# A change to a kernel

A Trainium2 kernel in raw Bass. Each change is traced through the code before it is run; then its result is given, and at the end why.

## The inputs

From the reference program:

~~~python
D_MODEL = 1024
BATCH = 1
SEQ = 1024
DEPTH = 1
GLA_HEADS = 4
GLA_DK = 64
GLA_DV = 128
GLA_RANK = 16
GLA_TAU = 16.0
GLA_CHUNK = 16
DIFF_HEADS = 4
DIFF_DH = 64
DIFF_DV = 2 * DIFF_DH
Q_BLOCK = 128
ALIBI_MAX_BIAS = 8.0
D_FF = 2816
EPS = 1e-6
N_BRANCH = 2
N_MOD = 9
GLA_KW = GLA_HEADS * GLA_DK
GLA_VW = GLA_HEADS * GLA_DV
DIFF_QW = DIFF_HEADS * 2 * DIFF_DH
DIFF_VW = DIFF_HEADS * DIFF_DV
IN_SIZES = (GLA_KW, GLA_KW, GLA_VW, GLA_VW, GLA_RANK, DIFF_QW, DIFF_QW, DIFF_VW, N_BRANCH * D_MODEL)
IN_COLS = GLA_KW * 2 + GLA_VW * 2 + GLA_RANK + DIFF_QW * 2 + DIFF_VW + N_BRANCH * D_MODEL
kernel_name = "hybrid_gla_diffattn_macaron_adaln"
_drawn_inputs = setup_inputs
def setup_inputs(seed: int = 0) -> dict:
    key = jax.random.key(seed)
    ks = jax.random.split(key, 24)
    L, D = DEPTH, D_MODEL
    nrm = jax.random.normal
    def gain(k, n):
        return 1.0 + 0.02 * nrm(k, (L, n), jnp.float32)
    return {
        "x": nrm(ks[0], (BATCH, SEQ, D), jnp.float32),
        "c": nrm(ks[1], (BATCH, D), jnp.float32),
        "w_ada": nrm(ks[2], (L, D, N_MOD * D), jnp.float32) * (0.5 * D ** -0.5),
        "b_ada": 0.02 * nrm(ks[3], (L, N_MOD * D), jnp.float32),
        "ffn1_norm": gain(ks[4], D),
        "ffn1_w_in": nrm(ks[5], (L, D, 2 * D_FF), jnp.float32) * D ** -0.5,
        "ffn1_w_out": nrm(ks[6], (L, D_FF, D), jnp.float32) * D_FF ** -0.5,
        "mix_norm": gain(ks[7], D),
        "w_in": nrm(ks[8], (L, D, IN_COLS), jnp.float32) * D ** -0.5,
        "gla_alpha_w2": nrm(ks[9], (L, GLA_RANK, GLA_KW), jnp.float32) * GLA_RANK ** -0.5,
        "gla_alpha_b": 0.1 * nrm(ks[10], (L, GLA_KW), jnp.float32),
        "gla_head_norm": gain(ks[11], GLA_DV),
        "diff_lq1": 0.1 * nrm(ks[12], (L, DIFF_DH), jnp.float32),
        "diff_lk1": 0.1 * nrm(ks[13], (L, DIFF_DH), jnp.float32),
        "diff_lq2": 0.1 * nrm(ks[14], (L, DIFF_DH), jnp.float32),
        "diff_lk2": 0.1 * nrm(ks[15], (L, DIFF_DH), jnp.float32),
        "diff_head_norm": gain(ks[16], DIFF_DV),
        "w_branch_a": nrm(ks[17], (L, GLA_VW, D), jnp.float32) * GLA_VW ** -0.5,
        "w_branch_b": nrm(ks[18], (L, DIFF_VW, D), jnp.float32) * DIFF_VW ** -0.5,
        "w_out": nrm(ks[19], (L, D, D), jnp.float32) * D ** -0.5,
        "ffn2_norm": gain(ks[20], D),
        "ffn2_w_in": nrm(ks[21], (L, D, 2 * D_FF), jnp.float32) * D ** -0.5,
        "ffn2_w_out": nrm(ks[22], (L, D_FF, D), jnp.float32) * D_FF ** -0.5,
        "final_norm": 1.0 + 0.02 * nrm(ks[23], (D,), jnp.float32),
    }
def setup_inputs(seed=0):
    import zlib
    import numpy as np
    out = dict(_drawn_inputs(seed))
    spreads = {}
    factors = {'b_ada': 2.951,
     'ffn1_norm': 8.0,
     'mix_norm': 8.0,
     'gla_alpha_b': 8.0,
     'gla_head_norm': 23.342,
     'diff_lq1': 7.387,
     'diff_lk1': 3.125,
     'diff_lq2': 64.0,
     'diff_lk2': 6.233,
     'diff_head_norm': 64.0,
     'ffn2_norm': 30.442,
     'final_norm': 8.42}
    for name, (base, spread) in spreads.items():
        noise = np.random.default_rng([zlib.crc32(name.encode()), seed]).standard_normal(out[name].shape)
        drawn = base * np.exp(spread * noise) if base else spread * noise
        out[name] = __import__('jax').numpy.asarray(drawn.astype(out[name].dtype))
    for name, factor in factors.items():
        out[name] = (out[name] * factor).astype(out[name].dtype)
    return out
~~~

## The kernel

This version passes the check below. Parts that the changes do not touch are left out, as marked.

~~~python
import numpy as np
import concourse.bass as bass
from concourse import mybir
from contextlib import ExitStack
import itertools
F32 = mybir.dt.float32
F32R = mybir.dt.float32r
I32 = mybir.dt.int32
ALU = mybir.AluOpType
ACT = mybir.ActivationFunctionType
AX = mybir.AxisListType
P = 128
D = 1024
S = 1024
KT = D // P
TT = S // P
HALF = S // 2
# ... lines 18 to 23 left out
N_MOD = 9
SLOTS = 3
HS_SLOTS = 2 * SLOTS
TILE_HS = 7 * (FT - CLASSIC)
DOWN_STEPS = 7 * PAIRS
FFN_HS = 8 + TILE_HS + DOWN_STEPS
GLA_H, GLA_DK, GLA_DV, GLA_RANK, GLA_TAU = 4, 64, 128, 16, 16.0
DIFF_H, DIFF_DH, DIFF_DV, ALIBI = 4, 64, 128, 8.0
# ... lines 32 to 41 left out
EC = (LEVELS + 2) * P
U_GA, U_GQ, U_GK, U_GV = 0, 1, 3, 5
U_HEAD, U_BRANCH = 9, 25
U_OUT = U_BRANCH + 12
# ... lines 46 to 59 left out
H_B00, H_B10, H_T2, H_T1, H_T3, H_B11, H_T4 = range(7)
# ... lines 61 to 66 stand in the diff
                     ("final_norm", KT), ("c", KT), ("gla_head_norm", 1), ("diff_head_norm", 1)):
# ... lines 68 to 70 left out
def build_program(nc, a, out):
    ctx = ExitStack()
    with ctx:
        def sb(name, shape, dt=F32):
            return ctx.enter_context(nc.sbuf_tensor(name, shape, dt))
        def sem(name):
            return ctx.enter_context(nc.semaphore(name))
        ident = sb("ident", [P, P])
        ones = sb("ones", [P, P])
        vec = sb("vec", [P, P])
        vecT = sb("vecT", [P, P])
        mod = sb("mod", [P, N_MOD * KT])
        scale_c = sb("scale_c", [P, 3, KT])
        gate_c = sb("gate_c", [P, 2, KT])
        dsh = sb("dsh", [P, 2, 4])
        c_act = sb("c_act", [P, KT])
        eps_c = sb("eps_c", [P, 1])
        lams = sb("lams", [P, 6])
# ... lines 89 to 94 left out
        x_rs = sb("x_rs", [P, TT])
# ... lines 96 to 100 left out
        w_hi = sb("w_hi", [P, SLOTS, D], F32R)
        w_lo = sb("w_lo", [P, SLOTS, D], F32R)
        def stage():
            return ExitStack()
        def at(st_, name, shape, dt=F32):
            return st_.enter_context(nc.sbuf_tensor(name, shape, dt))
        FRONT = 18 * 1024
        with stage() as st_:
# ... lines 109 to 119 stand in the diff
            root_diag = at(st_, "root_diag", [P, TT, P])
            sq_out = at(st_, "sq_out", [P, D])
        with stage() as st_:
            at(st_, "pad_un", [P, (FRONT + 32 * 1024) // 4])
            unf = at(st_, "unf", [P, 4, 4, HALF])
# ... lines 125 to 180 left out
        rstd = [ffn_rstd, mix_rstd, ffn_rstd, ffn_rstd]
# ... lines 182 to 187 left out
        def un_place(n, hf, k):
            return (unm if n == 1 else unf)[:, hf + 2 * (k // 4), k % 4, :]
        def block_of(hf, kappa):
            if hf == 0:
                return b_low[:, kappa, 0], b_low[:, kappa, 1]
            both = t4 if kappa == 0 else b11
            return both[:, 0], both[:, 1]
        def u_place(n, hf, k):
            if n == 1:
                return u_hi[:, hf, k, :], u_lo[:, hf, k, :]
            hi, lo = block_of(hf, k // 4)
            return hi[:, k % 4, :], lo[:, k % 4, :]
# ... lines 200 to 252 left out
        ps = [ctx.enter_context(nc.psum_tensor(f"ps{i}", [P, HALF], F32)) for i in range(8)]
        def fm(name):
            return vecT[:, ROWS[name][0]:ROWS[name][1]]
# ... lines 256 to 258 left out
        vecT_ready = sem("vecT_ready")
        c_ready = sem("c_ready")
        x_in = [sem(f"x_in{j}") for j in range(TT // 2)]
        x_t = sem("x_t")
        h_act = sem("h_act")
        ada_in = [sem(f"ada_in{j}") for j in range(KT)]
        ada_used = sem("ada_used")
        quarter_in, QUARTER_BASE = ada_in[:7], (32, 32, 32, 32, 32, 32, 32)
        quarter_rest = [sem(f"quarter_rest{j}") for j in range(2)]
        block_done, BLOCK_BASE = vec_t, 1
        h_dve = sem("h_dve")
# ... lines 270 to 282 stand in the diff
        hs_ready = sem("hs_ready")
        hs_used = sem("hs_used")
        combined = sem("combined")
        classic_done = sem("classic_done")
# ... lines 287 to 293 left out
        ada_sum = sem("ada_sum")
        mod_ready = sem("mod_ready")
        scale_ready = sem("scale_ready")
# ... lines 297 to 305 left out
        rstd_ready = sem("rstd_ready")
        un_ready = sem("un_ready")
        uhi_ready = sem("uhi_ready")
        un2_ready = sem("un2_ready")
        ulo_dve = sem("ulo_dve")
        ulo_pool = sem("ulo_pool")
# ... lines 312 to 381 left out
        lam_s = sem("lam_s")
        lam_ps = sem("lam_ps")
        lam_e = sem("lam_e")
# ... lines 385 to 397 left out
        gate_kept = sem("gate_kept")
# ... lines 399 to 405 stand in the diff
        o_dve = sem("o_dve")
        diag_ready = sem("diag_ready")
        o_stored = sem("o_stored")
        block = ctx.enter_context(nc.Block())
# ... lines 410 to 459 left out
        X_BANK = (0, 1, 4, 5)
        GAIN_BANK = (5, 6, 7, 4)
        Z_BANK = (2, 3, 6, 7)
        def x_copied(engine, i):
            if i < TT and i % 2:
# ... lines 465 to 473 stand in the diff
                   [(hf, k) for hf in range(2) for k in range(LATE, KT)], by_product]
# ... lines 475 to 482 left out
        def add_count(n, hf, k):
            return (n - 1) * 2 * (KT - 1) + added(n).index((hf, k)) + 1
        def ms_bank(n, hf):
            if n == 1:
# ... lines 487 to 497 stand in the diff
            return min(HALF, (i + 1) * P - cc * HALF)
        def half(hf):
            return slice(hf * HALF, (hf + 1) * HALF)
        def tile(t):
            return slice(t * P, (t + 1) * P)
# ... lines 503 to 509 left out
        def k_products(eng, t, c, levels):
            for l in levels:
# ... lines 512 to 521 stand in the diff
            return ada_acc
        def tile_hs(f, t):
            return f * FFN_HS + 8 + 7 * (t - CLASSIC)
# ... lines 525 to 561 left out
        def weight_sum(engine, f, n, odd):
# ... lines 563 to 576 left out
            elif which == Q_S1:
                engine.tensor_tensor(q2, q2, q3, ALU.add).then_inc(done, 1)
            else:
                engine.wait_ge(done, sum_count(f, Q_S2, k))
# ... lines 581 to 587 stand in the diff
            j = n % 4
# ... lines 589 to 661 left out
        def narrow(w, part=0):
# ... lines 663 to 677 left out
        def _(sp):
# ... lines 679 to 692 left out
            def gate_col(f, slot, t, freed):
                ffn_columns(f, slot, bass.ds(t * P, P), freed)
            def up_col(f, slot, t, freed):
                ffn_columns(f, slot, bass.ds(D_FF + t * P, P), freed)
# ... lines 697 to 703 stand in the diff
            def hidden_out(f, t):
# ... lines 705 to 717 left out
            def down(f):
# ... lines 719 to 741 left out
                for i in range(10, DOWN_STEPS):
                    hidden_in(f, i)
                    if i == 12:
# ... lines 745 to 754 stand in the diff
                    sp.wait_ge(half_used, i - 1)
                k, c = q // 2, q % 2
                sp.dma_start(ada_half[:, c, :], a["w_ada"][0][k * P:(k + 1) * P, bass.ds(m * D + c * HALF, HALF)]
# ... lines 758 to 766 stand in the diff
# ... lines 767 to 785 left out
            for t in range(TT):
                sp.dma_start(x_tile[t], a["x"][0][t * P:(t + 1) * P, :]).then_inc(x_in[t // 2], 16)
                if t == 3:
                    for name, (r0, r1) in ROWS.items():
                        src = a[name] if name in ("final_norm",) else a[name][0]
# ... lines 791 to 799 stand in the diff
                columns(u, w, slice(c, c + P))
# ... lines 801 to 891 left out
        def _(pool):
# ... lines 893 to 948 left out
            def classic_low(f, c):
                pool.wait_ge(hs_high, 8 * f + 2 * c + 2)
                slot_low(c % SLOTS).then_inc(hs_ready, 2)
# ... lines 952 to 955 left out
            def adds(n, first=0, last=2 * KT):
                for hf, k in SQUARES[n][first:last]:
# ... lines 958 to 963 left out
                    nc.gpsimd.tensor_tensor(rstd[n][hf], rstd[n][hf], sq_b[n][c % 2], ALU.add).then_inc(sq_used, 1)
            def lows(n, hf, ks):
                for k in ks:
# ... lines 967 to 983 stand in the diff
                                            ALU.subtract).then_inc(w_split, 1)
                    lows(n, 0, (1,))
                    unit_low(1)
                    lows(n, 0, (3, 5))
                    split_unit(U_GQ + 1)
                    lows(n, 0, (7,))
                    pool.wait_ge(mod_ready, N_MOD - 1)
                    pool.wait_ge(x_ready, DOWN_STEPS)
                    nc.gpsimd.memset(low, 1.0).then_inc(low_init, 1)
                else:
                    adds(n, 0, 14)
                    classic_low(1, 0)
                    lows(n, 0, (1,))
# ... lines 997 to 1005 stand in the diff
                nc.gpsimd.tensor_tensor(lo, t_raw_place(q, what, i), hi.bitcast(F32), ALU.subtract).then_inc(tlo_pool, 1)
            def token_sums(q):
                pool.wait_ge(uhi_ready, piece(q, 1, KT - 1) + 1)
                pool.wait_ge(un2_ready, piece(q, 1, KT - 1) // 2 + 1)
# ... lines 1010 to 1090 left out
            def gates():
                token_sums(1)
                t_low(1, "T2", 3)
                t_low(1, "T1", 3)
# ... lines 1095 to 1106 stand in the diff
            split_unit(U_GK)
# ... lines 1108 to 1130 left out
        def _(act):
# ... lines 1132 to 1156 left out
            def unit_high(u):
# ... lines 1158 to 1161 left out
                else:
                    nc.scalar.activation(w_hi[:, u, :], w_raw[:, u, :], ACT.Copy).then_inc(w_high, 1)
            def keep_low(hf):
                act.wait_ge(low_init, 1)
                act.wait_ge(ga_done, hf + 1)
# ... lines 1167 to 1173 stand in the diff
                        unit_high(1)
                    if n == 1 and (hf, k) == (0, 7):
                        squares(n, 12, 16)
                    if n == 1 and (hf, k) == (1, 0):
                        root(n, 1)
                    if n == 1 and (hf, k) == (1, 6):
                        keep_low(0)
                    if n == 2 and (hf, k) == (0, 2):
                        classic_high(1, 1)
                    if n == 2 and (hf, k) == (0, 4):
                        squares(n, 14, 15)
                    if n == 2 and (hf, k) == (0, 6):
                        squares(n, 15, 16)
                    if n == 2 and (hf, k) == (1, 0):
                        classic_high(1, 2)
                        root(n, 1)
                    j = piece(n, hf, k)
                    sh = mod[:, 3 * n * KT + k:3 * n * KT + k + 1]
                    act.wait_ge(un_ready, j + 1)
                    un = un_place(n, hf, k)
                    nc.scalar.activation(u_place(n, hf, k)[0], un, ACT.Identity, bias=sh).then_inc(uhi_ready, 1)
                    if k % 2:
                        act.wait_ge(uhi_ready, j + 1)
                        nc.scalar.activation(un, un, ACT.Identity, bias=sh).then_inc(un2_ready, 1)
# ... lines 1198 to 1254 left out
            def classic_high(f, c):
                act.wait_ge(w_in_sem[c % SLOTS], 16 * raw_loads(f, c))
                if f == 1 and c < SLOTS:
                    act.wait_ge(unit_done, MIX_UNITS - SLOTS + c + 1)
                if f + c > 0:
                    act.wait_ge(hs_high, 8 * f + 2 * c)
                nc.scalar.activation(w_hi[:, c % SLOTS, :], w_raw[:, c % SLOTS, :], ACT.Copy).then_inc(hs_high, 2)
            def classic(f):
                def t_highs(what):
# ... lines 1264 to 1270 stand in the diff
                    classic_high(f, 3)
                else:
                    classic_silu(f, 0, 0)
                    act.wait_ge(hs_used, f * FFN_HS + 2)
# ... lines 1275 to 1593 left out
            def x_square(t):
                act.wait_ge(x_in[t // 2], 32)
                if t > 0:
# ... lines 1597 to 1607 stand in the diff
                act.wait_ge(sq_ready, 8 * hf + 8)
                nc.scalar.activation(x_rs[:, tokens], x_ss[:, tokens], ACT.Ln, bias=eps_c[:, 0:1],
# ... lines 1610 to 1628 stand in the diff
                x_copy(2 * t)
                if t == 2:
                    act.wait_ge(vecT_ready, 1)
                    nc.scalar.activation(c_act[:], fm("c"), ACT.Silu).then_inc(c_ready, 1)
                    nc.scalar.preload_act_table_set("natural_log_exp_and_others")
                if t >= 4:
                    x_copy(2 * t + 1)
                if t % 4 == 3:
# ... lines 1637 to 1649 stand in the diff
            nc.scalar.preload_act_table_set("natural_log_exp_and_others")
            first_root(2, 0, 14)
            classic_high(1, 0)
            norm(2)
            ffn(1)
            for i in range(8):
                kg, t = i // 4, i % 4
# ... lines 1657 to 1665 left out
            for j in range(4):
                act.wait_ge(y_t, 8 + j + 1)
                nc.scalar.activation(o_tile[4 + j][:, half(0)], ps[j][:], ACT.Copy,
                                     scale=rs_col[:, j:j + 1]).then_inc(o_ready, 1)
            act.wait_ge(o_ready, 12)
# ... lines 1671 to 1692 stand in the diff
                    nc.vector.tensor_scalar(acc, ada_half[:, c, :], c_act[:, 0:1], None,
                                            ALU.mult).then_inc(half_used, 1)
                else:
                    dve.wait_ge(half_used, i - 1)
                    nc.vector.scalar_tensor_tensor(acc, ada_half[:, c, :], c_act[:, k:k + 1],
                                                   acc, ALU.mult, ALU.add).then_inc(half_used, 1)
            def chunk_out(m):
                dve.wait_ge(ada_sum, m + 1)
                nc.vector.tensor_tensor(mod[:, bass.ds(m * KT, KT)], sum_cols(m), vecT[:, bass.ds(m * KT, KT)],
                                        ALU.add).then_inc(mod_ready, 1)
            def scale(n, g):
                m = 3 * n + 1
                dve.wait_ge(mod_ready, m + 1)
                nc.vector.scalar_tensor_tensor(scale_c[:, n, :], mod[:, m * KT:(m + 1) * KT], 1.0, fm(g),
                                               ALU.add, ALU.mult).then_inc(scale_ready, 1)
            def out_residual(m, hf):
# ... lines 1709 to 1712 left out
                nc.vector.scalar_tensor_tensor(h[:, m, half(hf)], ps[2 * ((m + 1) % 4) + hf][:],
# ... lines 1714 to 1733 stand in the diff
                    if n == 2 and i in (5, 7):
                        adds(2, 12 + i // 7, 13 + i // 7)
                    if i < 2 * KT:
# ... lines 1737 to 1759 stand in the diff
                low_of(1, 2)
                un_of(1, 5)
                un_of(1, 6)
# ... lines 1763 to 1785 left out
            def token_sums(q):
                sh = 3 * q * KT + 4
                nc.vector.tensor_tensor(dsh[:, q // 2, :], mod[:, sh:sh + 4], mod[:, sh - 4:sh], ALU.subtract).then_inc(dsh_ready, 1)
                dve.wait_ge(dsh_ready, q + 1)
                dve.wait_ge(uhi_ready, piece(q, 1, KT - 1) + 1)
                dve.wait_ge(un_ready, piece(q, 1, KT - 1) + 1)
# ... lines 1792 to 1798 stand in the diff
# ... lines 1799 to 1939 left out
            def ffn(f):
# ... lines 1941 to 1944 left out
# ... lines 1945 to 1951 stand in the diff
                nc.vector.tensor_tensor(out_, x, hi.bitcast(F32), ALU.subtract).then_inc(done, 1)
            def low_scaled(out_, x, scale, hi, done):
                nc.vector.scalar_tensor_tensor(out_, x, scale, hi.bitcast(F32), ALU.mult, ALU.subtract).then_inc(done, 1)
# ... lines 1955 to 1972 left out
            def mixer():
# ... lines 1974 to 2209 left out
                for br in range(2):
                    for m in range(KT):
# ... lines 2212 to 2219 left out
                        for hf in range(2):
# ... lines 2221 to 2232 left out
                            else:
                                nc.vector.tensor_tensor(sig_b[hf], sig, product, ALU.mult).then_inc(gz_ready, 1)
                                dve.wait_ge(gz_ready, 2 * m + hf + 1)
                                nc.vector.tensor_tensor(z[m][:, half(hf)], z[m][:, half(hf)], sig_b[hf],
                                                        ALU.add).then_inc(zz_ready, 1)
                low_z((6, 7))
                dve.wait_ge(h_back, 16)
                for m, hf in [(m, hf) for m in range(LATE) for hf in range(2)] + [(m, 0) for m in range(LATE, KT)]:
# ... lines 2241 to 2247 stand in the diff
            x_copy(1)
            x_copy(3)
# ... lines 2250 to 2259 left out
            for j in range(2):
                nc.vector.tensor_tensor_reduce(out=lamj[:], in0=lamv[0:1, 2 * j, :], in1=lamv[0:1, 2 * j + 1, :],
                                               scale=1.0, scalar=0.0, op0=ALU.mult, op1=ALU.add,
# ... lines 2263 to 2278 stand in the diff
            norm(2)
# ... lines 2280 to 2291 left out
        def _(pe):
            def three(out_, w, x, start, stop):
                for q, (i, j) in enumerate(((0, 0), (0, 1), (1, 0))):
                    mm = nc.tensor.matmul(out_, w[i], x[j], start=(start and q == 0), stop=(stop and q == 2))
                return mm
            def mean_square(n, hf):
                pe.wait_ge(sq_used, half_added(n, hf))
                nc.tensor.matmul(ms_bank(n, hf)[:], ones[:], rstd[n][hf], start=True, stop=True).then_inc(ms_done, 1)
# ... lines 2300 to 2303 left out
            def first_units():
                for hf, k in by_half:
# ... lines 2306 to 2324 left out
                            second_query(0, k_)
# ... lines 2326 to 2339 stand in the diff
                for k in range(KT):
                    if first is not None:
                        pe.wait_ge(made, first + 2 * k + 2)
                    c = slice(k * P, (k + 1) * P)
                    for w, u in ((w_hi, u_hi), (w_hi, u_lo), (w_lo, u_hi)):
                        for hf in range(2):
                            mm = nc.tensor.matmul(ps[bank + hf][:], w[:, slot, c], u[:, hf, k, :],
                                                  start=(k == 0 and u is u_hi and w is w_hi),
                                                  stop=(k == KT - 1 and w is w_lo))
                    if after is not None and k < KT - 1:
# ... lines 2350 to 2378 stand in the diff
                hi, lo = block
                for k in range(4):
                    c = slice(ring % 2 * HALF + k * P, ring % 2 * HALF + (k + 1) * P)
# ... lines 2382 to 2496 left out
            def down(f):
                for n in range(DOWN_STEPS):
# ... lines 2499 to 2517 left out
                    mm.then_inc(hs_used, 1)
# ... lines 2519 to 2524 stand in the diff
                    fast_tile(f, t)
                down(f)
            def mixer():
# ... lines 2528 to 2823 left out
                for hf in range(2):
                    for m in range(LATE, KT):
                        slot = (U_OUT + m) % SLOTS
# ... lines 2827 to 2829 left out
                        for k in range(KT):
                            mm = three(ps[2 * ((m + 1) % 4) + hf][:], (w_hi[:, slot, tile(k)], w_lo[:, slot, tile(k)]),
                                       (u_hi[:, hf, k, :], u_lo[:, hf, k, :]), k == 0, k == KT - 1)
                        mm.then_inc(unit_done if hf else out_half, 1)
# ... lines 2834 to 2865 stand in the diff
# ... lines 2866 to 2901 left out
~~~

## The check

Each version is built for the chip and then run in the instruction-level simulator with its race detector on. The run must end, and the outputs must be finite and agree with the reference within bounds. A version can fail by a data race, a semaphore race, a deadlock, NaN or inf, wrong values, a read of memory that it has not written, or a refusal by the build. The simulator fills memory that was never written with NaN and refuses most reads of bytes that still belong to an earlier tile. The race detector takes semaphore waits and drains, with what follows from them, as order. Queue order serves between TensorE's matmuls and transposes, except in the row-tile case below; on another engine it does not order a compute instruction's write after an earlier compute instruction's read, whatever the distance. It also counts as data races, when nothing orders them, two engines on one PSUM bank and 32-partition quadrant, reads included; two matmuls from different row tiles of one tiling mode into one bank and quadrant; and two Pool instructions in which different Q7 cores both read or both write the same 16 partitions, the cores being counted from each operand's start partition. A wait on an engine's compute instruction covers its earlier compute instructions. Most reads of SBUF or PSUM bytes last written under another tensor's name are refused, padding included.

## Change 1, to the kernel above

~~~diff
--- before.py
+++ after.py
@@ -61,6 +61,7 @@
 Q_S3, Q_S2, Q_S1, Q_S4 = range(4)
 Q_PART = 6
 READS = 4 * 7
+H_ACT, H_DVE = 12, 4
 ROWS = {}
 _n = 0
 for _name, _rows in (("b_ada", N_MOD * KT), ("ffn1_norm", KT), ("mix_norm", KT), ("ffn2_norm", KT),
@@ -109,11 +110,14 @@
             at(st_, "pad_pro", [P, FRONT // 4])
             x_tile = [at(st_, f"x_tile{j}", [P, D])[:] for j in range(TT)]
             at(st_, "pad_sq", [P, 32 * 1024 // 4])
-            ada_full = at(st_, "ada_full", [P, 2 * KT, D])
+            ada_late = [at(st_, "ada_late0", [P, KT, HALF])]
+            ada_early = at(st_, "ada_early", [P, 2 * KT, HALF])
+            ada_late.append(at(st_, "ada_late1", [P, KT, HALF]))
         with stage() as st_:
             at(st_, "pad_acc", [P, 10 * 1024 // 4])
             ada_acc01 = [at(st_, f"ada_acc{j}", [P, D])[:] for j in range(2)]
         with stage() as st_:
+            at(st_, "pad_lam", [P, 8 * 1024 // 4])
             lamv = at(st_, "lamv", [1, 4, DIFF_DH])
             lamj = at(st_, "lamj", [1, DIFF_DH])
         with stage() as st_:
@@ -270,13 +274,14 @@
         gate_high, GATE_HIGH = h_dve, 4
         root_ready = sem("root_ready")
         gate_low, GATE_LOW = root_ready, TT
-        gate_used, GATE_USED = x_t, 4 * TT
-        gate_sum, GATE_SUM = h_act, 4 * TT - 4
+        gate_used, GATE_USED = x_t, 2 * TT + 2
+        gate_sum, GATE_SUM = h_act, H_ACT
         gate_p1, GATE_P1 = c_ready, 1
         gate_step, GATE_STEP = vecT_ready, 1
         gate_out, GATE_OUT = vec_in, 16 * len(ROWS)
         half_in = [sem(f"half_in{j}") for j in range(2)]
         half_used = sem("half_used")
+        late_in, LATE_IN = [quarter_rest[0], quarter_rest[1], half_in[0], half_in[1]], 64
         dsh_ready = sem("dsh_ready")
         gate_ready = sem("gate_ready")
         hs_high = sem("hs_high")
@@ -399,7 +404,8 @@
         pa_done = sem("pa_done")
         gz_ready = sem("gz_ready")
         gains_ready = sem("gains_ready")
-        gate_sig, GATE_SIG = gains_ready, 2
+        part_ready, PART_READY = gains_ready, 2
+        gate_sig, GATE_SIG = gains_ready, 4
         gate_in = ((w2_in, 48), (lam_in, 64), (ada_in[7], 32), (lam_ps, 1))
         y_t = sem("y_t")
         o_ready = sem("o_ready")
@@ -465,9 +471,10 @@
                 engine.wait_ge(h_dve, i // 2 + 1)
             else:
                 engine.wait_ge(h_act, i // 2 + 1 if i < TT else i - 3)
-        def x_group(i):
-            return (i // 2, i % 2) if i < 2 * TT else (4 * (i // 8 - 2) + i % 8 // 2, i % 2)
+        def ada_part(m, k, c):
+            return ada_early[:, m * KT + k, :] if c == 0 else ada_late[m][:, k, :]
         by_half = [(hf, k) for hf in range(2) for k in range(KT)]
+        by_quarter = [(hf, 4 * kg + j) for kg in range(2) for hf in range(2) for j in range(4)]
         LATE = KT - SLOTS
         by_product = [(hf, 4 * kg + j) for hf, kg in ((1, 0), (0, 1), (0, 0), (1, 1)) for j in range(4)]
         SQUARES = [by_half, by_product, [(hf, k) for k in range(LATE) for hf in range(2)] +
@@ -487,11 +494,11 @@
                 return ps[(1, 4)[hf]]
             return ps[5] if (n, hf) == (3, 1) else ps[2 + hf]
         def root_place(n, hf):
-            return ms_bank(n, hf)[:] if n in (1, 2) else rstd[n][hf]
+            return ms_bank(n, hf)[:] if n < 3 else rstd[n][hf]
         def half_added(n, hf):
             return max(add_count(n, *x) for x in added(n) if x[0] == hf)
         def piece(n, hf, k):
-            return (2 * n + hf) * KT + k
+            return 8 * (k // 4) + 4 * hf + k % 4 if n == 0 else (2 * n + hf) * KT + k
         def out_res(m, hf):
             return 2 * m + hf + 1 if m < LATE else 2 * LATE + hf * SLOTS + m - LATE + 1
         def width(i, cc):
@@ -512,10 +519,10 @@
                 e = first_halves(ed[c][:, l * P:(l + 1) * P], l)
                 mult = eng.tensor_tensor(e, e, first_halves(gk[c][:, tile(t)], l), ALU.mult)
             return mult
-        def sum_cols(m):
-            if m == 1:
-                return ps[6][:, KT:2 * KT]
-            return ps[7 if m in (0, 3, 5, 7) else 3][:, 0:KT]
+        def sum_cols(m, part=0):
+            if m < 2:
+                return (ps[7][:, 0:KT], ps[6][:, KT:2 * KT])[m] if part == 0 else ps[1][:, m * KT:(m + 1) * KT]
+            return ps[7 if m in (3, 5, 7) else 3][:, 0:KT]
         def acc_of(m):
             if isinstance(m, int) and m < 2:
                 return ada_acc01[m]
@@ -581,7 +588,7 @@
                 engine.tensor_tensor(q1, q1, s2_place(k), ALU.subtract).then_inc(done, 1)
         def quarter_loaded(f, name, k):
             if name in ("Q01", "Q11") and k >= Q_PART:
-                return quarter_rest[("Q01", "Q11").index(name)], 16 * (f + 1)
+                return quarter_rest[("Q01", "Q11").index(name)], LATE_IN + 16 * (f + 1)
             j = {"Q00": 6 if k < 2 else 0 if k < 8 else (1 if k < 10 else 2), "Q10": 3, "Q01": 4, "Q11": 5}[name]
             return quarter_in[j], QUARTER_BASE[j] + 16 * (f + 1)
         def x_loaded(f, n):
@@ -697,7 +704,7 @@
             def columns_in(f, r):
                 c = r - SLOTS
                 if c < 4:
-                    freed = f * FFN_HS + 2 * max(c, 1 - f) + 2 if c >= 0 else None
+                    freed = f * FFN_HS + 2 * max(c, 2 - 2 * f) + 2 if c >= 0 else None
                 else:
                     freed = tile_hs(f, c // 2) + 6 + c % 2
                 (up_col if r % 2 else gate_col)(f, r % SLOTS, r // 2, freed)
@@ -745,10 +752,9 @@
                         quarter_load(f, quarter_in[5], q11[:, 0:Q_PART, :], 1, 1, 0, Q_PART)
                     if i == 15:
                         quarter_load(f, quarter_rest[1], q11[:, Q_PART:PAIRS, :], 1, 1, Q_PART, PAIRS)
-            def ada_whole(m, k):
-                slot = m * KT + k
-                sp.dma_start(ada_full[:, slot, :], a["w_ada"][0][k * P:(k + 1) * P, m * D:(m + 1) * D]
-                             ).then_inc(ada_in[k // 2 if m == 0 else KT // 2 + k // 2], 16)
+            def ada_first(m, k, c):
+                sp.dma_start(ada_part(m, k, c), a["w_ada"][0][k * P:(k + 1) * P, m * D + c * HALF:m * D + (c + 1) * HALF]
+                             ).then_inc(late_in[k // 2] if c else ada_in[k], 16)
             def ada_piece(m, q):
                 i = 2 * KT * (m - 2) + q
                 if not (isinstance(i, int) and i < 2):
@@ -758,9 +764,15 @@
                              ).then_inc(half_in[c], 16)
             def ffn(f):
                 if f == 0:
+                    for k in range(KT):
+                        for m in range(2):
+                            ada_first(m, k, 0)
                     gate_col(f, 0, 0, None)
                     up_col(f, 1, 0, None)
                     gate_col(f, 2, 1, None)
+                    for k in range(KT):
+                        for m in range(2):
+                            ada_first(m, k, 1)
                 else:
                     for r, load in enumerate((gate_col, up_col, gate_col)):
                         sp.wait_ge(w_split, MIX_UNITS - SLOTS + r + 1)
@@ -791,9 +803,6 @@
                         sp.dma_start(vec[r0:r1, :], src.rearrange("(r c) -> r c", c=P)).then_inc(vec_in, 16)
             for j, name in enumerate(("diff_lq1", "diff_lk1", "diff_lq2", "diff_lk2")):
                 sp.dma_start(lamv[0:1, j, :], a[name]).then_inc(lam_in, 16)
-            for m in range(2):
-                for k in range(KT):
-                    ada_whole(m, k)
             ffn(0)
             W = a["w_in"][0]
             def mix_columns(u, w, c):
@@ -967,17 +976,19 @@
                     j = piece(n, hf, k)
                     hi, lo = u_place(n, hf, k)
                     pool.wait_ge(un2_ready, j // 2 + 1)
-                    if n == 0:
-                        pool.wait_ge(uhi_ready, j + 1)
                     nc.gpsimd.tensor_tensor(lo, un_place(n, hf, k), hi.bitcast(F32), ALU.subtract).then_inc(ulo_pool, 1)
             def norm(n):
                 if n == 0:
                     first_low(0, 0)
                     first_low(1, 0)
+                    lows(n, 0, (1, 3))
+                    lows(n, 1, (1,))
+                    classic_low(0, 2)
+                    lows(n, 1, (3,))
                     first_low(0, 1)
-                    lows(n, 0, (1,))
                     first_low(1, 1)
-                    lows(n, 0, (3, 5, 7))
+                    lows(n, 0, (5, 7))
+                    lows(n, 1, (5, 7))
                 elif n == 1:
                     pool.wait_ge(w_high, U_GA + 1)
                     nc.gpsimd.tensor_tensor(narrow(ga_w, 1), narrow(w_raw), narrow(ga_w).bitcast(F32),
@@ -997,9 +1008,8 @@
                     classic_low(1, 1)
                     lows(n, 0, (3, 5, 7))
                     classic_low(1, 2)
-                lows(n, 1, (1, 3, 5, 7))
-                if n == 0:
-                    classic_low(0, 2)
+                if n > 0:
+                    lows(n, 1, (1, 3, 5, 7))
             def t_low(q, what, i):
                 hi, lo = t_place(q, what, i)
                 pool.wait_ge(thi_ready, thi_index(q, what, i))
@@ -1095,12 +1105,6 @@
                 pool.wait_ge(spill, 16)
                 for t in range(GATE_TILES):
                     gate_tile(t)
-            pool.wait_ge(lam_s, 2)
-            for t in range(TT):
-                if t % 4 == 0:
-                    pool.wait_ge(rstd_ready, t // 4 + 1)
-                nc.gpsimd.tensor_scalar(root_diag[:, t, :], ident[:], x_rs[:, t:t + 1], None,
-                                        ALU.mult).then_inc(root_ready, 1)
             norm(0)
             ffn(0)
             norm(1)
@@ -1167,7 +1171,7 @@
                 nc.scalar.activation(low[0:2 * GLA_RANK, half(hf)], ps[hf][0:2 * GLA_RANK, :],
                                      ACT.Copy).then_inc(low_ready, 1)
             def norm(n, first=0, last=2 * KT):
-                for hf, k in by_half[first:last]:
+                for hf, k in (by_half if n else by_quarter)[first:last]:
                     if n == 1 and (hf, k) == (0, 2):
                         unit_high(0)
                     if n == 1 and (hf, k) == (0, 4):
@@ -1264,7 +1268,6 @@
                     for i in range(4):
                         t_high(2 * f, what, i)
                 if f == 0:
-                    classic_high(f, 2)
                     classic_silu(f, 0, 0)
                     classic_silu(f, 0, 1)
                     act.wait_ge(hs_used, f * FFN_HS + 2)
@@ -1597,11 +1600,9 @@
                     act.wait_ge(sq_ready, 2 * t)
                 nc.scalar.activation(sq_out[:], x_tile[t], ACT.Square, accum_out=x_ss[:, t:t + 1]).then_inc(sq_ready, 2)
             def x_copy(i):
-                t, kg = x_group(i)
-                tokens = slice(t % 4 * P, (t % 4 + 1) * P)
-                out_ = h[:, 4 * kg:4 * kg + 4, tile(t)] if i < 2 * TT else unf[:, t // 4 + 2 * kg, :, tokens]
+                t, kg = i // 2, i % 2
                 act.wait_ge(x_t, i + 1)
-                nc.scalar.activation(out_, ps[X_BANK[i % 4]][:].rearrange("p (k s) -> p k s", k=4),
+                nc.scalar.activation(h[:, 4 * kg:4 * kg + 4, tile(t)], ps[X_BANK[i % 4]][:].rearrange("p (k s) -> p k s", k=4),
                                      ACT.Copy).then_inc(h_act, 1)
             def x_root(hf):
                 tokens = slice(4 * hf, 4 * hf + 4)
@@ -1610,19 +1611,10 @@
                                      scale=1.0 / D).then_inc(ln_ready, 1)
                 act.wait_ge(ln_ready, hf + 1)
                 nc.scalar.activation(x_rs[:, tokens], x_rs[:, tokens], ACT.Exp, scale=-0.5).then_inc(rstd_ready, 1)
-            def first_norm():
-                act.wait_ge(scale_ready, 1)
-                act.wait_ge(h_act, 4 * TT - 4)
-                for hf, k in by_half:
-                    j = piece(0, hf, k)
-                    un = un_place(0, hf, k)
-                    if k % 2:
-                        nc.scalar.activation(un, un, ACT.Identity, bias=mod[:, k:k + 1],
-                                             scale=scale_c[:, 0, k:k + 1]).then_inc(un2_ready, 1)
-                        act.wait_ge(un2_ready, j // 2 + 1)
-                    else:
-                        act.wait_ge(un_ready, j + 2)
-                    nc.scalar.activation(u_place(0, hf, k)[0], un, ACT.Copy).then_inc(uhi_ready, 1)
+                act.wait_ge(rstd_ready, hf + 1)
+                for t in range(4 * hf, 4 * hf + 4):
+                    nc.scalar.activation(root_diag[:, t, :], ident[:], ACT.Copy,
+                                         scale=x_rs[:, t:t + 1]).then_inc(root_ready, 1)
             act.wait_ge(const_ready, 4)
             for t in range(TT):
                 x_square(t)
@@ -1637,13 +1629,9 @@
                     x_root(t // 4)
             act.wait_ge(lam_ps, 1)
             nc.scalar.activation(lams[:, 2:4], ps[6][:, 0:2], ACT.Exp).then_inc(lam_e, 1)
-            for i in range(2 * TT, 4 * TT - 2):
-                x_copy(i)
-            classic_high(0, 0)
-            for i in range(4 * TT - 2, 4 * TT):
-                x_copy(i)
-            classic_high(0, 1)
-            first_norm()
+            for c in range(3):
+                classic_high(0, c)
+            norm(0)
             ffn(0)
             norm(1, 2)
             mixer()
@@ -1671,22 +1659,39 @@
             act.dma_start(out[0][(TT - 1) * P:S, half(0)], o_tile[TT - 1][:, half(0)]).then_inc(o_stored, 16)
         @block.vector
         def _(dve):
-            def chunk(m):
-                acc = acc_of(m)
+            def first_chunks(c):
                 for k in range(KT):
-                    piece_ = ada_full[:, KT * m + k, :]
-                    dve.wait_ge(ada_in[m * KT // 2 + k // 2], 32)
-                    if k == 0:
-                        nc.vector.tensor_scalar(acc, piece_, c_act[:, 0:1], None, ALU.mult).then_inc(ada_used, 1)
-                    else:
-                        dve.wait_ge(ada_used, KT * m + k)
-                        nc.vector.scalar_tensor_tensor(acc, piece_, c_act[:, k:k + 1], acc,
-                                                       ALU.mult, ALU.add).then_inc(ada_used, 1)
+                    if c == 0:
+                        dve.wait_ge(ada_in[k], 32)
+                    elif k % 2 == 0:
+                        dve.wait_ge(late_in[k // 2], LATE_IN)
+                    for m in range(2):
+                        acc = ada_acc01[m][:, half(c)]
+                        if k == 0:
+                            nc.vector.tensor_scalar(acc, ada_part(m, k, c), c_act[:, 0:1], None, ALU.mult).then_inc(ada_used, 1)
+                        else:
+                            dve.wait_ge(ada_used, 2 * KT * c + 2 * k + m - 1)
+                            nc.vector.scalar_tensor_tensor(acc, ada_part(m, k, c), c_act[:, k:k + 1], acc,
+                                                           ALU.mult, ALU.add).then_inc(ada_used, 1)
+            def first_mods(c):
+                four = slice(4 * c, 4 * c + 4)
+                dve.wait_ge(ada_sum, c + 1)
+                for m in range(2):
+                    nc.vector.tensor_tensor(mod[:, m * KT + 4 * c:m * KT + 4 * c + 4], sum_cols(m, c)[:, four],
+                                            vecT[:, m * KT + 4 * c:m * KT + 4 * c + 4],
+                                            ALU.add).then_inc(mod_ready if c else part_ready, 1)
+                if c:
+                    dve.wait_ge(mod_ready, 2)
+                else:
+                    dve.wait_ge(part_ready, PART_READY + 2)
+                nc.vector.scalar_tensor_tensor(scale_c[:, 0, four], mod[:, KT + 4 * c:KT + 4 * c + 4], 1.0,
+                                               fm("ffn1_norm")[:, four], ALU.add, ALU.mult).then_inc(scale_ready, 1)
+                dve.wait_ge(scale_ready, c + 1)
             def ada_piece(m, q):
                 i = 2 * KT * (m - 2) + q
                 k, c = q // 2, q % 2
                 acc = ada_acc[:, c * HALF:(c + 1) * HALF]
-                dve.wait_ge(half_in[c], 16 * (KT * (m - 2) + k + 1))
+                dve.wait_ge(half_in[c], LATE_IN + 16 * (KT * (m - 2) + k + 1))
                 if q < 2:
                     if not (isinstance(m, int) and m == 2):
                         dve.wait_ge(ada_sum, m)
@@ -1714,20 +1719,24 @@
                                                mod[:, 5 * KT + m:5 * KT + m + 1], h[:, m, half(hf)],
                                                ALU.mult, ALU.add).then_inc(res_ready, 1)
             def un_of(n, i):
-                hf, k = by_half[i]
+                hf, k = (by_half if n else by_quarter)[i]
                 j = piece(n, hf, k)
                 if k == 0:
-                    dve.wait_ge(rstd_ready, 2 * n + hf + 1)
+                    if n == 0:
+                        dve.wait_ge(x_t, 2 * TT + hf + 1)
+                        dve.wait_ge(h_act, H_ACT)
+                    else:
+                        dve.wait_ge(rstd_ready, 2 * n + hf + 1)
                 nc.vector.scalar_tensor_tensor(un_place(n, hf, k), root_place(n, hf), scale_c[:, n, k:k + 1],
                                                h[:, k, half(hf)], ALU.mult, ALU.mult).then_inc(un_ready, 1)
             def low_of(n, i):
-                hf, k = by_half[i]
+                hf, k = (by_half if n else by_quarter)[i]
                 dve.wait_ge(uhi_ready, piece(n, hf, k) + 1)
                 hi, lo = u_place(n, hf, k)
                 nc.vector.scalar_tensor_tensor(lo, un_place(n, hf, k), mod[:, 3 * n * KT + k:3 * n * KT + k + 1],
                                                hi.bitcast(F32), ALU.add, ALU.subtract).then_inc(ulo_dve, 1)
             def norm(n, first=0):
-                dve.wait_ge(scale_ready, n + 1)
+                dve.wait_ge(scale_ready, n + 2)
                 for i in range(first, 2 * KT + 1):
                     if n == 2 and i in (3, 6):
                         out_residual(KT - 2 if i == 3 else KT - 1, 1)
@@ -1737,23 +1746,12 @@
                         un_of(n, i)
                     if i % 2:
                         low_of(n, i - 1)
-            def first_norm():
-                dve.wait_ge(scale_ready, 1)
-                dve.wait_ge(h_act, 20)
-                for i in range(0, 2 * KT + 2, 2):
-                    if i == KT:
-                        dve.wait_ge(h_act, 28)
-                    if i < 2 * KT:
-                        hf, k = by_half[i]
-                        un = un_place(0, hf, k)
-                        nc.vector.tensor_scalar(un, un, scale_c[:, 0, k:k + 1], mod[:, k:k + 1], ALU.mult,
-                                                ALU.add).then_inc(un_ready, 2)
-                    if i > 0:
-                        hf, k = by_half[i - 2]
-                        hi, lo = u_place(0, hf, k)
-                        dve.wait_ge(uhi_ready, piece(0, hf, k) + 1)
-                        nc.vector.tensor_tensor(lo, un_place(0, hf, k), hi.bitcast(F32),
-                                                ALU.subtract).then_inc(ulo_dve, 1)
+            def first_norm(c):
+                for i in range(8 * c, 8 * c + 9):
+                    if i < 8 * c + 8:
+                        un_of(0, i)
+                    if i % 2:
+                        low_of(0, i - 1)
             def second_norm():
                 low_of(1, 0)
                 un_of(1, 4)
@@ -1792,7 +1790,7 @@
                 for i in range(3):
                     u00, u01, u10, u11 = [(unm if q == 1 else unf)[:, j, i] for j in range(4)]
                     shift = mod[:, sh + i:sh + i + 1]
-                    if i == 1 or q == 0:
+                    if i == 1:
                         if i == 1:
                             dve.wait_ge(un2_ready, piece(q, 1, 5) // 2 + 1)
                             dve.wait_ge(ulo_pool, piece(q, 1, 5) // 2 + 1)
@@ -1945,7 +1943,7 @@
                 if f == 0:
                     scale(1, "mix_norm")
                     scale(2, "ffn2_norm")
-                    dve.wait_ge(scale_ready, 3)
+                    dve.wait_ge(scale_ready, 4)
                 dve.wait_ge(gate_ready, f + 1)
                 down(f)
             def low_part(out_, x, hi, done):
@@ -2241,7 +2239,7 @@
                     out_residual(m, hf)
                 out_residual(LATE, 1)
             def x_copy(i):
-                t, kg = x_group(i)
+                t, kg = i // 2, i % 2
                 dve.wait_ge(x_t, i + 1)
                 nc.vector.tensor_copy(h[:, 4 * kg:4 * kg + 4, tile(t)],
                                       ps[X_BANK[i % 4]][:].rearrange("p (k s) -> p k s", k=4)).then_inc(h_dve, 1)
@@ -2263,16 +2261,16 @@
                                                accum_out=lams[0:1, j:j + 1]).then_inc(lam_s, 1)
                 dve.wait_ge(lam_s, j + 1)
             dve.wait_ge(c_ready, 1)
-            chunk(0)
+            first_chunks(0)
+            first_mods(0)
+            first_norm(0)
+            first_chunks(1)
+            first_mods(1)
+            first_norm(1)
             dve.wait_ge(lam_e, 1)
             nc.vector.tensor_tensor(lams[:, 4:5], lams[:, 3:4], lams[:, 2:3], ALU.subtract).then_inc(lam_ready, 1)
             dve.wait_ge(lam_ready, 1)
             nc.vector.tensor_scalar(lams[:, 5:6], lams[:, 4:5], -LAM_INIT, None, ALU.add).then_inc(lam_ready, 1)
-            chunk(1)
-            chunk_out(0)
-            chunk_out(1)
-            scale(0, "ffn1_norm")
-            first_norm()
             ffn(0)
             second_norm()
             mixer()
@@ -2326,14 +2324,17 @@
                     if hf == 1:
                         mm = second_query(1, k)
                 mm.then_inc(unit_done, 1)
+            def first_sums(c):
+                pe.wait_ge(ada_used, 2 * KT * (c + 1))
+                for m in range(2):
+                    for j in range(4 * c, 4 * c + 4):
+                        mm = nc.tensor.matmul(sum_cols(m, c)[:, j:j + 1], ada_acc01[m][:, tile(j)], ones[:, 0:1],
+                                              start=True, stop=True)
+                mm.then_inc(ada_sum, 1)
             def column_sums(m):
-                if isinstance(m, int) and m < 2:
-                    pe.wait_ge(ada_used, KT * (m + 1))
-                else:
-                    pe.wait_ge(half_used, 2 * KT * (m - 1))
-                acc = acc_of(m)
+                pe.wait_ge(half_used, 2 * KT * (m - 1))
                 for j in range(KT):
-                    mm = nc.tensor.matmul(sum_cols(m)[:, j:j + 1], acc[:, tile(j)], ones[:, 0:1], start=True, stop=True)
+                    mm = nc.tensor.matmul(sum_cols(m)[:, j:j + 1], ada_acc[:, tile(j)], ones[:, 0:1], start=True, stop=True)
                 mm.then_inc(ada_sum, 1)
             def project(n, slot, bank, first=None, made=None, after=None):
                 pe.wait_ge(w_split, n + 1)
@@ -2350,29 +2351,45 @@
                         for t in ((0, 1) if k == 0 else (k + 1,)):
                             after(t)
                 return mm
+            def classic_step(f, t, hf, i, k):
+                unit = 2 * t + i
+                if t == 0 or (f == 0 and i == 0 and k < 4):
+                    j = piece(2 * f, hf, k)
+                    pe.wait_ge(ulo_pool if k % 2 else ulo_dve, j // 2 + 1)
+                hi, lo = block_of(hf, k // 4)
+                mm = three(ps[4 - 4 * t + 2 * i + hf][:],
+                           (w_hi[:, unit % SLOTS, tile(k)], w_lo[:, unit % SLOTS, tile(k)]),
+                           (hi[:, k % 4, :], lo[:, k % 4, :]), k == 0, k == KT - 1)
+                if k == KT - 1:
+                    if hf == (1, 0)[t]:
+                        mm.then_inc(hs_used, 2)
+                    else:
+                        mm.then_inc(classic_done, 1)
+            def first_quarters():
+                pe.wait_ge(hs_ready, 2)
+                for hf in range(2):
+                    for k in range(4):
+                        for i in range(2):
+                            classic_step(0, 0, hf, i, k)
+                pe.wait_ge(hs_ready, 4)
+                for hf in range(2):
+                    if hf == 1:
+                        first_sums(1)
+                        pe.wait_ge(mod_ready, 2)
+                    for k in range(4):
+                        classic_step(0, 1, hf, 0, k)
             def classic(f, t):
-                n = 2 * f
                 for hf in ((0, 1), (1, 0))[t]:
                     order = [(k, i) for i in range(2) for k in range(KT)]
-                    if (t, hf) == (0, 0) or (f, t) == (1, 0):
+                    if (t, hf) == (0, 0) or (f, t) in ((1, 0), (0, 0)):
                         order = [(k, i) for k in range(KT) for i in range(2)]
                     for k, i in order:
-                        unit = 2 * t + i
-                        pe.wait_ge(hs_ready, (2 if k < 4 else 4) if (f, t) == (0, 0) else f * FFN_HS + 2 * unit + 2)
-                        if t == 0:
-                            j = piece(n, hf, k)
-                            pe.wait_ge(ulo_pool if k % 2 else ulo_dve, j // 2 + 1)
-                        hi, lo = block_of(hf, k // 4)
-                        mm = three(ps[4 - 4 * t + 2 * i + hf][:],
-                                   (w_hi[:, unit % SLOTS, tile(k)], w_lo[:, unit % SLOTS, tile(k)]),
-                                   (hi[:, k % 4, :], lo[:, k % 4, :]), k == 0, k == KT - 1)
-                        if k == KT - 1:
-                            if hf == (1, 0)[t]:
-                                mm.then_inc(hs_used, 2)
-                            else:
-                                mm.then_inc(classic_done, 1)
-                        if (t, hf, i, k) == (0, 0, 0, 4) and n == 2:
-                            mean_square(n, 1)
+                        if f == 0 and k < 4 and (t, i) != (1, 1):
+                            continue
+                        pe.wait_ge(hs_ready, 6 if (f, t) == (0, 0) else f * FFN_HS + 2 * (2 * t + i) + 2)
+                        classic_step(f, t, hf, i, k)
+                        if (t, hf, i, k) == (0, 0, 0, 4) and f == 1:
+                            mean_square(2, 1)
             def product(n, block, bank, first):
                 pe.wait_ge(hs_ready, n + 1)
                 ring = ring_of(n)
@@ -2519,6 +2536,8 @@
                     if n == MS_AT:
                         mean_square(2 * f + 1, 0)
             def ffn(f):
+                if f == 0:
+                    first_quarters()
                 classic(f, 0)
                 classic(f, 1)
                 for t in range(CLASSIC, FT):
@@ -2834,32 +2853,29 @@
                         if (hf, m) == (1, LATE):
                             mean_square(2, 0)
             pe.wait_ge(const_ready, 4)
-            for i in range(4 * TT):
-                t, kg = x_group(i)
+            for i in range(2 * TT):
+                t, kg = i // 2, i % 2
                 if i == 5:
                     pe.wait_ge(vec_in, 16 * len(ROWS))
                     nc.tensor.transpose(ps[7][:, 0:N_ROWS], vec[0:N_ROWS, :], ident[0:N_ROWS, 0:N_ROWS]).then_inc(vec_t, 1)
-                if i == 2 * TT:
-                    pe.wait_ge(lam_s, 2)
-                    nc.tensor.matmul(ps[6][:, 0:2], ones[0:1, :], lams[0:1, 0:2], start=True, stop=True).then_inc(lam_ps, 1)
-                if i < 2 * TT and kg == 0:
+                if kg == 0:
                     pe.wait_ge(x_in[t // 2], 32)
-                if i >= 2 * TT and kg == 0:
-                    pe.wait_ge(root_ready, t + 1)
                 if i >= 4:
                     x_copied(pe, i - 4)
                 for k in range(4):
-                    out_, block = ps[X_BANK[i % 4]][:, tile(k)], x_tile[t][:, tile(4 * kg + k)]
-                    if i < 2 * TT:
-                        mm = nc.tensor.transpose(out_, block, ident[:])
-                    else:
-                        mm = nc.tensor.matmul(out_, block, root_diag[:, t, :], start=True, stop=True)
+                    mm = nc.tensor.transpose(ps[X_BANK[i % 4]][:, tile(k)], x_tile[t][:, tile(4 * kg + k)], ident[:])
                 mm.then_inc(x_t, 1)
-                if i == 3 * TT - 1:
-                    column_sums(0)
-                if i == 4 * TT - 1:
-                    column_sums(1)
-            pe.wait_ge(h_act, 4 * TT - 4)
+            pe.wait_ge(lam_s, 2)
+            nc.tensor.matmul(ps[6][:, 0:2], ones[0:1, :], lams[0:1, 0:2], start=True, stop=True).then_inc(lam_ps, 1)
+            for hf in range(2):
+                pe.wait_ge(root_ready, 4 * hf + 4)
+                for t in range(4 * hf, 4 * hf + 4):
+                    mm = nc.tensor.matmul(ps[2 + hf][:, tile(t % 4)], ones[:], root_diag[:, t, :], start=True, stop=True)
+                mm.then_inc(x_t, 1)
+            pe.wait_ge(vecT_ready, 1)
+            first_sums(0)
+            pe.wait_ge(h_act, H_ACT)
+            pe.wait_ge(h_dve, H_DVE)
             ffn(0)
             mixer()
             ffn(1)
~~~

### Trace

1. The hunks, in order.
- `H_ACT, H_DVE = 12, 4`: constants for the x copies.
- Stage tensors: `ada_full` (64 KiB) becomes `ada_late0` (16), `ada_early` (32), `ada_late1` (16); `pad_lam` moves `lamv`/`lamj` up 8 KiB.
- Semaphore aliases: `GATE_USED` 2*TT+2 = 18, `GATE_SUM` 12, `late_in` with `LATE_IN` 64, `part_ready` on `gains_ready`, `GATE_SIG` 4.
- Helpers: `ada_part`, `by_quarter`, `root_place`, `piece`, `sum_cols`, `quarter_loaded`, `columns_in`.
- SP: `ada_first` loads around the first weight loads.
- Pool: new `norm(0)` order; root_diag work removed.
- ACT: root_diag work added, `first_norm` removed, three `classic_high` calls.
- DVE: `first_chunks`, `first_mods`, `first_norm(c)`, `scale_ready` counts plus one.
- PE: `first_sums`, `classic_step`, `first_quarters`, new prologue with rstd products in ps[2] and ps[3].

2. x copies. `x_copied(pe, i)` sends odd t to one engine, even to another in its left-out lines; the printed calls settle it. ACT: `x_copy(2 * t)` for t = 0..7 gives 8, plus `x_copy(2 * t + 1)` for t = 4..7 gives 4: 12. DVE: `x_copy(1)`, `x_copy(3)`, with 5 and 7 in left-out lines: 4. `H_ACT` and `H_DVE` agree. In `x_copied`, an i below 8 and odd waits `h_dve >= i//2+1`; even waits `h_act >= i//2+1`; for i ≥ 8, `i-3`: i = 8 gives 5, i = 15 gives 12. Right. DVE `un_of` waits `h_act >= 12`, and its own h copies have no printed wait on `h_dve`. Are DVE's four copies covered before DVE reads h? At k == 0 it waits `x_t >= 2*TT+hf+1 = 17`. The final product behind `x_t` 17 follows on PE queue waits `x_copied(pe, i-4)` for i up to 15, thus items 1, 3, 5, 7 on `h_dve` to 4. A wait on an engine's instruction covers what PE had waited for, so h is ordered.

3. x_t counts. PE increments 16 in the x loop, then 17 and 18. `GATE_USED` = 18 matches. `h_act` is 12, `GATE_SUM` = `H_ACT`. `gains_ready`: base 2 formerly, now two `part_ready` increments from `first_mods(0)`. Who makes the first two? `gains_ready` counted 2 before `GATE_SIG`. The wait `part_ready >= PART_READY + 2 = 4` in `first_mods(0)` then needs two earlier increments at the prologue. The lines just after `x_copy(3)` on DVE are left out, and most gate names reuse prologue semaphores, whose base is fixed then. This suits a prologue producer before `lamj`, where vecT is scaled; the two gains are `gla_head_norm` and `diff_head_norm`. The placement is unseen, and `GATE_SIG = 4` counts consistently.

4. root_diag. ACT writes it after `rstd_ready >= hf+1`, with `ident` covered by `const_ready >= 4`. `rstd_ready` for n = 0 gets two increments from x_root, as before. The matmul takes `ones.T @ diag(rstd)`, giving the token's rstd on every partition, `ps[2+hf][:, tile(t%4)]`. `root_ready` totals 8 = `GATE_LOW` TT. PE waits 4 and 8. Does `root_place(0, hf)` name the same bank? `ms_bank(0, hf)` falls to `ps[2 + hf]` if n = 0 takes the last return; the printed branches are n == 1 and (3,1), and the return. Good. X_BANK is 0, 1, 4, 5, so banks 2 and 3 are free then.

Each of four matmuls into one bank has start=True over disjoint columns; none accumulates, and the Trainium skill's PSUM page says first_mm clears only bits, not data. Reads as fp32 are legal; `un_of` takes one PSUM input and h from SBUF, so the one-PSUM-input rule holds.

5. Bank 7 and bank 1 sums. `sum_cols(0, 0)` is ps[7] columns 0..7, where the vec transpose went; `vecT_ready >= 1` precedes `first_sums(0)`. `sum_cols(1, 0)` is ps[6] columns 8..15, while ACT reads ps[6][:, 0:2] by Exp after `lam_ps`. Does PE writing ps[6] collide with ACT's Exp? PE: the lam matmul increments `lam_ps`, then root products wait `root_ready >= 8`, then first_sums. On ACT, the loop `for t in range(TT)` with `x_root(1)` at t = 7 comes before `wait_ge(lam_ps, 1)` and the Exp. So `root_ready` 8 comes before the Exp in ACT's program and does not cover it. Does `ada_used >= 16` cover it? DVE `first_chunks(0)` waits `c_ready` and `ada_in`, neither after the Exp. `h_act` is waited only after `first_sums(0)`. In the old code, `column_sums(1)`, which wrote ps[6] columns 8..15, came after i = 31, whose `x_copied(pe, 27)` wait required an ACT copy issued after the Exp. That order is gone.

6. Could anything else order the Exp before `first_sums(0)`? The waits between are `root_ready >= 8`, `vecT_ready >= 1`, `ada_used >= 16`. `vecT_ready` comes from the vec_t copy. DVE's `lam_e` wait moved after `first_norm(1)`; formerly it stood between chunk(0) and chunk(1), so `ada_used >= 16` also covered the Exp. Now `ada_used` 16 is reached before `wait_ge(lam_e, 1)`. So the Exp read of ps[6] columns 0:2 and the PE write of ps[6] columns 8..11 share a bank and all quadrants with no printed order.

7. Does timing separate them, and does the detector care? The check counts two engines on one bank and quadrant, reads included, with order only from semaphore waits and drains and what follows from them. The PE page orders PE's own work, nothing on ACT. The Exp usually runs early, but nothing in the semaphores says so. One more route: `c_act` and `c_ready` are at t == 2, before. `ln_ready` and `x_rs` precede the Exp too. DVE's `first_mods(0)` then reads ps[6] after `ada_sum`, equally unordered with the Exp.

8. Does the order hold later by another path? PE's `hs_ready >= 2` in `first_quarters` comes via ACT `classic_high(0, 0)`, issued after the Exp, but after `first_sums(0)`. It cannot order the earlier write.

9. Remaining places, briefly. `first_sums(1)` writes ps[7] never again at part 1; `sum_cols(m, 1)` is ps[1] columns 0..15. Tile 0 uses banks 4 + 2i + hf, tile 1 unit 2 banks hf. PE runs it before unit 2's hf = 1 group opens ps[1], and `mod_ready >= 2` waits for DVE's read. That closes. But ps[6], ps[7] are unit 1's banks for classic tile 0: PE writes them after `ulo_dve` on k = 0, which DVE issues after `first_mods(0)` read the sums. Closes.

10. `piece(0, ...)`: (0,0..3) give 0..3, (1,0..3) 4..7, (0,4..7) 8..11, matching `by_quarter`. Pool's order (0,1),(0,3),(1,1),(1,3),(0,5),(0,7),(1,5),(1,7) gives `ulo_pool` 1..8 in order. `first_quarters` waits `hs_ready` 2, 4; Pool issues the third slot low before `first_low(0, 1)` and `first_low(1, 1)`. `late_in`: four loads per pair at 16 give 64 = `LATE_IN`; `ada_in` 32 for all eight suits `QUARTER_BASE`.

11. `scale_ready` gets two from `first_mods`, so scale(1), scale(2) reach 3 and 4; `norm(n)` waits n + 2. Closes. The lamv region shift cannot be totalled from the printed lines.

12. Ranking: the ps[6] conflict between ACT's Exp and PE's `first_sums(0)` is unordered on every schedule and falls in the prologue. No deadlock or numeric fault was found. The gains_ready base rests on a left-out line. The forecast is a data race through a PSUM bank conflict on ps[6].

Verdict before the run: it fails with a data race (chance of passing: 14 in 100).

### Result

The version failed with a data race.

~~~text
PsumBankConflict: PSUM bank conflict (core 0): PE WRITE(ps6) and the earlier Activation READ(ps6) both use PSUM bank 6, partitions 0-31, and nothing orders them: the earlier instruction is Activation instruction #34 and engine PE is only synchronized with Activation instructions through #33.
Prior Instruction I-3394 : ACT Activation wait:S[lam_ps]>=1 out=[dt.float32@lams_set+2:[[6, 128], [1, 2]]] in=[dt.float32@ps6_set:[[512, 128], [1, 2]], 0, 1, 0] func=ActivationFunctionType.Exp  update:S[lam_e]++1
Current Instruction I-11321 :  PE Matmult out=[dt.float32@ps6_set+8:[[512, 128], [1, 1]]] in=[dt.float32@ones_set:[[128, 128], [1, 1]], dt.float32@ada_acc1_set:[[1024, 128], [1, 128]]] start_tensor_calc=True stop_tensor_calc=True tile_size=(128, 128) tile_position=(0, 0) 
~~~

## Trying a fix

Steps 5 and 6 found this fault. The Activation read is #34, the Exp over `ps[6][:, 0:2]`; PE is synchronized only through #33. The PE write at `ps6_set+8` from `ada_acc1` is `first_sums(0)`. PE must wait for `lam_e` there, which also orders the later DVE read.

~~~diff
--- before.py
+++ after.py
@@ -2874,4 +2874,5 @@
                 mm.then_inc(x_t, 1)
             pe.wait_ge(vecT_ready, 1)
+            pe.wait_ge(lam_e, 1)
             first_sums(0)
             pe.wait_ge(h_act, H_ACT)
~~~

The wait puts the Exp before every PE write of `first_sums(0)`, and `ada_sum` carries that order to `first_mods(0)`. No cycle arises: the Exp needs `lam_ps`, which PE increments earlier, and ACT work that precedes the PE wait. No count or space changes. The remaining risk is a later fault that this one hid: the `gains_ready` base and the overlaid stage tensors rest on left-out lines. That keeps the forecast short of certainty. Chance of passing: 77 in 100.

The patched version passed the check.

The run confirms the cause: with the wait on `lam_e` the version passes in the simulator; it was not run on a chip. The patch cures the fault, since the writes of `first_sums(0)` to `ps[6]` now follow the Exp's completion. It gives up only a possible overlap of `first_sums(0)` with the Exp and keeps the rest of the change. The doubts that the forecast named about left-out lines led to no failure.

## Why change 1 failed

The check states the rule: two engines on one PSUM bank and quadrant need an order, reads included, and so at disjoint columns too. Before the change two paths gave it: `ada_used` 16 through DVE's wait between `chunk(0)` and `chunk(1)`, and item 31's wait for `h_act` 24, while only 12 ACT copies preceded the Exp.

The Trainium skill's PSUM page measured such overlaps at disjoint columns as `PSUM_COLLISION` with wrong reads, so on a chip an overlap of the two risks that error and a wrong Exp. Whether they would overlap here was not run.

The trace in hindsight. The trace's verdict was right. Step 5 found the pair and step 6 decided it: "`ada_used` 16 is reached before `wait_ge(lam_e, 1)`".

Step 2's "odd t to one engine, even to another" is false: the split is by item, `if i < TT and i % 2`, so odd items below 8 go to DVE.

Step 5's "`h_act` is waited only after `first_sums(0)`" is false: `x_copied(pe, i - 4)` waits for it in the x loop, up to 8. Those waits do not cover the Exp, because all 12 ACT copies precede it.

Step 3 guessed the producer of the first two `gains_ready` increments, and step 2 took DVE copies 5 and 7 from left-out lines.

Step 7's second pair, DVE's `first_mods(0)` read against the Exp, is ordered in the patched version through `lam_e`, PE and `ada_sum`.

To carry over. When a change moves a wait or removes a loop ahead of a PSUM access, list every earlier access by another engine to the same bank and 32-partition quadrants, disjoint columns included, and find the wait or drain that still orders each one.
